# A change to a kernel

A Trainium2 kernel in raw Bass. Each change is traced through the code before it is run; then its result is given, and at the end why.

## The inputs

From the reference program:

~~~python
D_MODEL = 2048
BATCH = 1
SEQ = 256
DEPTH = 1
N_MIXERS = 2
N_A_LAYERS = (DEPTH + N_MIXERS - 1) // N_MIXERS
N_B_LAYERS = DEPTH // N_MIXERS
HGRN_EXPAND = 128
HGRN_HEADS = D_MODEL // HGRN_EXPAND
HGRN_KEY_DIM = HGRN_HEADS * HGRN_EXPAND
HGRN_HEAD_V = D_MODEL // HGRN_HEADS
CHUNK = 64
CONV_WIDTH = 3
FFN_DIM = 5632
EPS = 1e-6
HEAD_DIM = 128
SB_HEADS = D_MODEL // (2 * HEAD_DIM)
GDN_HEADS = D_MODEL // (2 * HEAD_DIM)
SB_WIDTH = SB_HEADS * HEAD_DIM
GDN_WIDTH = GDN_HEADS * HEAD_DIM
D_MIX = SB_WIDTH + GDN_WIDTH
N_IN = 3 * SB_WIDTH + 4 * GDN_WIDTH + 2 * GDN_HEADS
SB_BLOCK = 128
SHORT_CONV = 4
N_MEM = 256
X_HEADS = 4
X_HEAD_DIM = 128
X_WIDTH = X_HEADS * X_HEAD_DIM
D_FF = (11 * D_MODEL) // 4
FFN_CONV = 3
_drawn_inputs = setup_inputs
def setup_inputs(seed=0):
    out = dict(first_inputs(seed))
    for name, value in second_inputs(seed + 1).items():
        if name != "x":
            out[name + "_2"] = value
    return out
def setup_inputs(seed=0):
    import zlib
    import numpy as np
    out = dict(_drawn_inputs(seed))
    spreads = {}
    factors = {'hgrn_gnorm': 3.05,
     'norm_post_mix': 3.175,
     'norm_pre_ffn': 3.008,
     'norm_post_ffn': 4.327,
     'mix_norm_2': 5.502,
     'gdn_norm_2': 8.0,
     'xattn_norm_2': 8.0,
     'mem_norm_2': 8.0,
     'ffn_norm_2': 6.218,
     'ffn_conv_bias_2': 6.364,
     'final_norm_2': 2.807}
    for name, (base, spread) in spreads.items():
        noise = np.random.default_rng([zlib.crc32(name.encode()), seed]).standard_normal(out[name].shape)
        drawn = base * np.exp(spread * noise) if base else spread * noise
        out[name] = __import__('jax').numpy.asarray(drawn.astype(out[name].dtype))
    for name, factor in factors.items():
        out[name] = (out[name] * factor).astype(out[name].dtype)
    return out
~~~

## The kernel

This version passes the check below. Parts that the changes do not touch are left out, as marked.

~~~python
from contextlib import ExitStack
import numpy as np
import concourse.bass as bass
from concourse import mybir
F32 = mybir.dt.float32
F32R = mybir.dt.float32r
U8 = mybir.dt.uint8
ALU = mybir.AluOpType
ACT = mybir.ActivationFunctionType
AXX = mybir.AxisListType.X
P = 128
T = 256
D = 2048
DT = D // P
F = 5632
FT = F // P
EPS = 1e-6
HEADS = 16
SLOTS = 4
# ... lines 20 to 32 left out
DOWN_BLOCKS = F // 512
# ... lines 34 to 38 left out
BLOCK_AT, GROUP_AT, _b, _g = {}, {}, 0, 0
for _name, _n in STREAM:
    BLOCK_AT[_name], GROUP_AT[_name] = _b, _g
# ... lines 42 to 48 left out
        self.sem, self.names, self.n = sem, names, len(names)
    def count(self, name, turn=0):
        return self.n * turn + self.names.index(name) + 2
# ... lines 52 to 55 left out
        self.sem, self.names = sem, names
    def count(self, name):
        return self.names.index(name) + 1
# ... lines 59 to 71 left out
def build(nc, xT, memT, stream, tail, vecs, gates, consts, masks, outT):
    ctx = ExitStack()
    with ctx:
        def sb(name, shape, dt=F32, stack=None):
            return (stack or ctx).enter_context(nc.sbuf_tensor(name, shape, dt))
        def sem(name):
            return ctx.enter_context(nc.semaphore(name))
        raw = sb("raw", [P, SLOTS, BLK])
        wts = sb("wts", [P, 2, SLOTS, BLK], F32R)
        whi, wlo = wts[:, 0], wts[:, 1]
# ... lines 82 to 94 left out
        with ExitStack() as st:
            memr = sb("memr", [P, DT, T], F32, st)
# ... lines 97 to 171 left out
        with ExitStack() as st:
            acts = sb("acts", [P, FT, 2 * T], F32R, st)
# ... lines 174 to 177 left out
        acc = ctx.enter_context(nc.psum_tensor("acc", [P, 4, 512], F32))
        ps = ctx.enter_context(nc.psum_tensor("ps", [P, 4, 512], F32))
        raw_in = [sem(f"raw_in{b}") for b in range(SLOTS)]
        hi_ready = sem("hi_ready")
        lo_ready = sem("lo_ready")
        blk_used = sem("blk_used")
        half_out = sem("half_out")
        evac = sem("evac")
        chunk_done = sem("chunk_done")
        chunk_out = sem("chunk_out")
        const_in, mem_in, out_done = sem("const_in"), sem("mem_in"), sem("out_done")
# ... lines 189 to 194 left out
        nV += [f"n7_{w}" for w in ("add0", "add1", "add2", "lo0", "lo1", "lo2", "lo3")]
        norm_act = Steps(sem("norm_act"), nA)
        norm_vec = Steps(sem("norm_vec"), nV)
        norm_pe = Steps(sem("norm_pe"), nP)
        act_names = {
            "n1": "h0 h1 h2 hi0 hi1 hi2 hi3 sq0 sq1 sq2 sq3 sq4 sq5 sq6 sq7 r dg rr",
# ... lines 201 to 217 stand in the diff
        hg_act = Steps(sem("hg_act"), names("ad ao"))
        hg_act_in = Steps(sem("hg_act_in"), names("sig"))
        hg_vec_in = Steps(sem("hg_vec_in"), names("g f"))
        hg_pool = Steps(sem("hg_pool"), names("k0 k1 k2 k3 k4 k5 k6"))
        hg_act_out = Steps(sem("hg_act_out"), names("osq sqh oln or"))
        hg_vec = Steps(sem("hg_vec"), names(
            "q k qb qf ks w1 lo1 up1 c0 w2 lo2 up2 c1 w3 lo3 up3 c2 w4 lo4 up4 c3 w5 "
            "lo5 up5 c4 w6 lo6 up6 c5 lo7 up7 c6"))
        hg_vec_out = Steps(sem("hg_vec_out"), names("sql og os hi lo"))
        hg_pe = Steps(sem("hg_pe"), names("diag g0 g1 g2 g3 g4 g5 g6 l128"))
# ... lines 228 to 232 left out
        gt_vec = Steps(sem("gt_vec"), names("tll half sum a sp g cum tot bgc"))
        gt_pe = Steps(sem("gt_pe"), names("both lg cum"))
        sb_act = Steps(sem("sb_act"), names("abs e l sph w hi"))
        sb_vec = Steps(sem("sb_vec"), names("zm sp spl w0 w lo"))
        sb_pe = Steps(sem("sb_pe"), names("z cs o"))
        gd_act_in = Steps(sem("gd_act_in"), names("silu sqk"))
        gd_act = Steps(sem("gd_act"), names(
            "ln r qe dt sz y1 vb kbe ktl y2 y3 y4 y5 y6 u0 nw"))
        gd_act_out = Steps(sem("gd_act_out"), names("vn osq oln or"))
        gd_vec_in = Steps(sem("gd_vec_in"), names("q0 q1 q2 q3 k0 k1 k2 k3 gbm bbm v0 v1 v2 v3"))
        gd_vec = Steps(sem("gd_vec"), names(
            "d k q Tm TT nl0 nl tt0 at0 at qd t0 t1 tt1 t2 tt2 t3 tt3 t4 tt4 t5 tt5 tt6 S"))
        gd_pool = Steps(sem("gd_pool"), names("z1 z2 z3 z4 z5 z6"))
        gd_vec_out = Steps(sem("gd_vec_out"), names("og os hi lo"))
        gd_pe = Steps(sem("gd_pe"), names(
            "ssq rows kk y0 tr y1 z1 y2 z2 y3 z3 y4 z4 y5 z5 y6 z6 uw S"))
        gd_pe_out = Steps(sem("gd_pe_out"), names("vn o os"))
        xa_act = Steps(sem("xa_act"), names("e0 e1 t0 t1 hi0 hi1"))
        xa_vec = Steps(sem("xa_vec"), names("mx0 nmx0 mx1 nmx1 rs0 p0 rs1 p1 lo0 lo1"))
# ... lines 252 to 258 left out
        def at(lap, k):
            return lap + k // SLOTS, k % SLOTS
        def round_hi(act, lap, k):
            r, b = at(lap, k)
            act.wait_ge(raw_in[b], 16 * r + 16)
            act.wait_ge(blk_used, SLOTS * r + b + 1)
            nc.scalar.activation(whi[:, b, :], raw[:, b, :], ACT.Copy).then_inc(hi_ready, 1)
        def take_lo(dve, lap, k):
            r, b = at(lap, k)
            dve.wait_ge(hi_ready, SLOTS * r + b + 1)
            nc.vector.tensor_tensor(wlo[:, b, :], raw[:, b, :], whi[:, b, :].bitcast(F32),
                                    ALU.subtract).then_inc(lo_ready, 1)
        def copy_half(act, lap, k, group, par):
            r, b = at(lap, k)
            act.wait_ge(blk_used, SLOTS * r + b + 1 + SLOTS)
            act.wait_ge(evac, group + 1)
            nc.scalar.activation(half[:, par], acc[:, 2 * par:2 * par + 2, T:2 * T],
                                 ACT.Copy).then_inc(half_out, 1)
        def evacuate(dve, dest, group, par, wide):
            dve.wait_ge(half_out, group - wide + 1)
            nc.vector.tensor_tensor(dest, acc[:, 2 * par:2 * par + 2, 0:T], half[:, par],
# ... lines 280 to 285 left out
        def evacuate_scaled(dve, dest, group, par, wide, plain, norm):
            sum_halves(dve, group, par, wide, plain)
            dve.wait_ge(NA[norm].sem, NA[norm].count("rr"))
# ... lines 289 to 292 left out
        def evacuate_tokens(dve, dest, group, par, wide, norm):
            sum_halves(dve, group, par, wide, 0)
            dve.wait_ge(NA[norm].sem, NA[norm].count("r"))
# ... lines 296 to 301 left out
        def weigh_tokens(c, b, q, src, kt, par, start, stop):
# ... lines 303 to 305 left out
            return nc.tensor.matmul(acc[:, 2 * par + c, 0:T], src[:, kt, T + c * P:T + (c + 1) * P],
                                    whi[:, b, w], start=False, stop=stop)
        def multiply(pe, lap, k, group, par, src, kb, first, last, side=None, norm=None,
                     tokens=False):
            r, b = at(lap, k)
            if kb == first:
                pe.wait_ge(evac, group + 1)
            if norm == "n7":
                pe.wait_ge(norm_vec.sem, norm_vec.count(f"n7_lo{kb}"))
            elif norm in ("n3", "n5"):
                pe.wait_ge(NV[norm].sem, NV[norm].count(f"l{kb}0"))
            elif norm is not None:
                pe.wait_ge(NV[norm].sem, NV[norm].count(f"lo{kb}"))
            pe.wait_ge(lo_ready, SLOTS * r + b + 1 + SLOTS)
            for n in range(2):
                for q in range(4):
                    kt = 4 * kb + q
                    start, stop = kt == 4 * first, kt == 4 * last + 3
                    if norm in ("n3", "n5") and n == 0 and q:
                        pe.wait_ge(NV[norm].sem, NV[norm].count(f"l{kb}{q}" if q < 3 else f"lo{kb}"))
                    if tokens:
                        mm = weigh_tokens(n, b, q, src, kt, par, start, stop)
                        continue
                    c = q * 256 + n * P
                    nc.tensor.matmul(acc[:, 2 * par + n, :], whi[:, b, c:c + P], src[:, kt, :],
                                     start=start, stop=False)
                    mm = nc.tensor.matmul(acc[:, 2 * par + n, 0:T], wlo[:, b, c:c + P],
                                          src[:, kt, 0:T], start=False, stop=stop)
                if n == 1:
                    mm.then_inc(blk_used, 1)
                if side is not None:
                    next(side, None)
        def weigh_wide(pe, lap, k, group, par, src, kts, start, stop, marks, side):
            r, b = at(lap, k)
            pe.wait_ge(lo_ready, SLOTS * r + b + 2 + SLOTS)
            if start:
                pe.wait_ge(evac, group + 1)
            for c in range(2):
                out = acc[:, 2 * par + c, :].rearrange("p (s n) -> p s n", s=2)
                for q, kt in enumerate(kts):
                    w = slice(kt % 4 * 256, (kt % 4 + 1) * 256)
                    high, low = src[:, kt, c * P:(c + 1) * P], src[:, kt, T + c * P:T + (c + 1) * P]
                    nc.tensor.matmul(out, high, whi[:, b:b + 2, w], start=start and q == 0, stop=False)
                    nc.tensor.matmul(out, high, wlo[:, b:b + 2, w], start=False, stop=False)
                    mm = nc.tensor.matmul(out, low, whi[:, b:b + 2, w], start=False,
                                          stop=stop and q == len(kts) - 1)
                    if q == len(kts) - 1 and marks:
                        if c == 1:
                            mm.then_inc(blk_used, 2)
                        elif stop:
                            mm.then_inc(chunk_done, 1)
                    if side is not None and q % 2:
                        next(side, None)
        def wide_done(eng, lap, k, name, grp, c):
            if c == 0:
                eng.wait_ge(chunk_done, WIDE_AT[name] + grp + 1)
            else:
                r, b = at(lap, k)
                eng.wait_ge(blk_used, SLOTS * r + b + 1 + SLOTS)
        def wide_product(eng, what, name, src, kbs, phase, mid, end, side=None, ready=None, held=False):
            lap = BLOCK_AT[name] // SLOTS
            first = 24 if phase else 0
            for f in range(4):
                grp = f + (4 if phase else 0)
                group = GROUP_AT[name] + grp
# ... lines 371 to 376 stand in the diff
                            if ready is not None:
                                ready(eng, kb)
                            steps = side
                            if side is None:
                                steps = slots(4, mid(f)) if i == 0 and f else None
                            weigh_wide(eng, lap, k, group, group % 2, src, range(4 * kb, 4 * kb + 4),
                                       i == 0, i + 2 == 2 * len(kbs), True, steps)
                        continue
# ... lines 385 to 392 left out
                    if held and final and f == 3:
                        continue
                    if i % 2 and side is not None:
                        next(side, None)
                    begun = k == 0 and name in ("down1", "down2", "xo")
                    begun = begun or what == "dve" and name == "hgout" and k == 30
                    if lap * SLOTS + k + AHEAD < N_BLOCKS and not begun:
# ... lines 400 to 404 left out
        def last_sum(dve, c):
            n = NORMS.index("n12")
            dve.wait_ge(NA["n12"].sem, NA["n12"].count(f"sq3{c}"))
            nc.vector.scalar_tensor_tensor(rc[:, n, c:c + 1], ss2[:, n, 0, c:c + 1], D * EPS, sst[:, n, 3, c:c + 1],
                                           ALU.add, ALU.add).then_inc(NV["n12"].sem, 1)
            dve.wait_ge(NV["n12"].sem, NV["n12"].count(f"s{c}"))
            nc.vector.reciprocal(rc[:, n, c:c + 1], rc[:, n, c:c + 1]).then_inc(NV["n12"].sem, 1)
        def last_factor(act, c):
            act.wait_ge(NV["n12"].sem, NV["n12"].count(f"c{c}"))
            nc.scalar.activation(factor("n12", c), factor("n12", c), ACT.Sqrt, scale=float(D)).then_inc(NA["n12"].sem, 1)
# ... lines 415 to 437 stand in the diff
            part = memr[:, 4 * f:4 * f + 4, c * P:(c + 1) * P]
            nc.vector.tensor_tensor(part, part, ps[:, c, 0:P].unsqueeze(1).broadcast_to([P, 4, P]),
                                    ALU.mult).then_inc(NV["n12"].sem, 1)
        def last_scalar(act):
            through = square_sums(act, "n12", "down2", x)
            def end(f, lap, k, grp, c):
                if f < 3:
                    through(f, lap, k, grp, c)
                    return
                if c == 0:
                    act.wait_ge(chunk_out, WIDE_AT["down2"] + grp + 1)
# ... lines 449 to 456 stand in the diff
            def end(f, lap, k, grp, c):
                if f == 3 and c == 0:
                    dve.wait_ge(NA["n12"].sem, NA["n12"].count("sq2"))
                    nc.vector.tensor_tensor(ss2[:, n, 0], sst[:, n, 0], sst[:, n, 1], ALU.add).then_inc(NV["n12"].sem, 1)
                    dve.wait_ge(NV["n12"].sem, NV["n12"].count("p1"))
                    nc.vector.tensor_tensor(ss2[:, n, 0], ss2[:, n, 0], sst[:, n, 2], ALU.add).then_inc(NV["n12"].sem, 1)
                through(f, lap, k, grp, c)
# ... lines 464 to 469 stand in the diff
        def skip(f, lap, k, grp, c):
            pass
        def onto(dve, name):
            def end(f, lap, k, grp, c):
                par = (GROUP_AT[name] + grp) % 2
                wide_done(dve, lap, k, name, grp, c)
                if grp >= 4:
                    dve.wait_ge(evac, GROUP_AT[name] + f + 3)
                nc.vector.tensor_tensor(x[:, f, c], x[:, f, c], acc[:, 2 * par + c, :],
                                        ALU.add).then_inc(evac if c else chunk_out, 1)
            return end
        def square(act, s, f, c, src):
            n = NORMS.index(s)
            if f:
                last = {"n1": f"sq{2 * f + c - 2}", "n4": f"sq{f - 1}{c}"}
                act.wait_ge(NA[s].sem, NA[s].count(last.get(s, f"sq{f - 1}")))
            return nc.scalar.activation(half[:, c].rearrange("p a t -> p (a t)"), src, ACT.Square,
                                        accum_out=sst[:, n, f, c:c + 1])
        def square_sums(act, s, name, src):
            def end(f, lap, k, grp, c):
                if c == 0:
                    act.wait_ge(chunk_out, WIDE_AT[name] + grp + 1)
                else:
                    act.wait_ge(evac, GROUP_AT[name] + grp + 3)
                ins = square(act, s, f, c, src[:, f, c])
                if c == 1 or s == "n2" and f == 3:
                    ins.then_inc(NA[s].sem, 1)
# ... lines 497 to 499 left out
        def total(dve, s, last="sq3"):
            n = NORMS.index(s)
            dve.wait_ge(NA[s].sem, NA[s].count(last))
            nc.vector.tensor_tensor(ss2[:, n], sst[:, n, 0:2], sst[:, n, 2:4], ALU.add).then_inc(NV[s].sem, 1)
            dve.wait_ge(NV[s].sem, NV[s].count("s2"))
            nc.vector.scalar_tensor_tensor(rc[:, n], ss2[:, n, 0], D * EPS, ss2[:, n, 1], ALU.add,
                                           ALU.add).then_inc(NV[s].sem, 1)
            dve.wait_ge(NV[s].sem, NV[s].count("s1"))
            nc.vector.reciprocal(rc[:, n], rc[:, n]).then_inc(NV[s].sem, 1)
        def root(act, s):
            act.wait_ge(NV[s].sem, NV[s].count("rc"))
            nc.scalar.activation(factor(s), factor(s), ACT.Sqrt, scale=float(D)).then_inc(NA[s].sem, 1)
        def diagonal(act, s):
            act.wait_ge(NA[s].sem, NA[s].count("r"))
            for c in range(2):
                ins = nc.scalar.activation(lnr[:, c * P:(c + 1) * P], ident, ACT.Copy, scale=factor(s, c))
            ins.then_inc(NA[s].sem, 1)
        def broadcast(pe, s, bank):
            pe.wait_ge(NA[s].sem, NA[s].count("dg"))
# ... lines 519 to 521 left out
            mm.then_inc(NP[s].sem, 1)
        def row_factor(act, s, bank):
            act.wait_ge(NP[s].sem, NP[s].count("b"))
            nc.scalar.activation(rr[:], ps[:, bank, 0:T], ACT.Copy).then_inc(NA[s].sem, 1)
        def feature_rows(kt):
            return ps[:, kt // 2 % 4, kt % 2 * T:(kt % 2 + 1) * T]
        def turn_tensor(pe, s, f, ready):
            if f >= 2:
                if s == "n12":
                    pe.wait_ge(NA[s].sem, NA[s].count(f"hi{f - 2}"))
                else:
                    pe.wait_ge(NV[s].sem, NV[s].count(f"lo{f - 2}"))
            for c in range(2):
                ready(pe, f, c)
                for j in range(4):
                    mm = nc.tensor.transpose(feature_rows(4 * f + j)[:, c * P:(c + 1) * P],
                                             x[:, f, c, j * P:(j + 1) * P], ident)
                    if s in ("n3", "n5") and c == 1 and j == 1:
                        mm.then_inc(NP[s].sem, 1)
            mm.then_inc(NP[s].sem, 1)
        def turn_scalar(act, s, f, gain, dest):
            for kt in range(4 * f, 4 * f + 4):
                if kt % 2 == 0:
                    early = kt % 4 == 0 and s in ("n3", "n5")
                    act.wait_ge(NP[s].sem, NP[s].count(f"t{f}0" if early else f"t{f}"))
                g = VEC_AT[gain] + kt
                ins = nc.scalar.activation(dest[:, kt, 0:T], feature_rows(kt), ACT.Copy, scale=vec[:, g:g + 1])
                if kt % 4 == 3 or kt % 4 == 1 and s in ("n3", "n5"):
                    ins.then_inc(NA[s].sem, 1)
# ... lines 551 to 554 left out
        def turn_vector(dve, s, f, gain):
            fine = s in ("n3", "n5")
            for kt in range(4 * f, 4 * f + 4):
                if kt % 2 == 0:
                    dve.wait_ge(NA[s].sem, NA[s].count(f"h{f}" if fine and kt % 4 == 0 else f"hi{f}"))
                ins = low_part(kt, feature_rows(kt), gain)
                if fine or kt % 4 == 3:
                    ins.then_inc(NV[s].sem, 1)
        def added(name):
            def ready(pe, f, c):
# ... lines 565 to 567 left out
                else:
                    pe.wait_ge(evac, GROUP_AT[name] + grp + 3)
            return ready
        def renewed(s):
            return lambda pe, f, c: pe.wait_ge(NV[s].sem, NV[s].count(f"x{f}{c}"))
# ... lines 573 to 588 left out
        def tail_tensor(pe, s, name):
# ... lines 590 to 592 left out
            pe.wait_ge(NV[s].sem, NV[s].count("lo2"))
# ... lines 594 to 610 left out
        def keep_first(dve):
            def end(f, lap, k, grp, c):
                par = (GROUP_AT["hgout"] + grp) % 2
                wide_done(dve, lap, k, "hgout", grp, c)
                nc.vector.tensor_copy(mt[:, f, c], acc[:, 2 * par + c, :]).then_inc(evac if c else chunk_out, 1)
            return end
        def weigh_gain(dve, f, c):
            dve.wait_ge(grow_in, 1)
            dve.wait_ge(NA["n2"].sem, NA["n2"].count("sq30" if f == 3 and c == 0 else f"sq{f}"))
            ins = nc.vector.tensor_tensor(mt[:, f, c], mt[:, f, c], gains(f), ALU.mult)
            if c or f == 3:
                ins.then_inc(NV["n2"].sem, 1)
        def keep_second(dve):
# ... lines 624 to 628 left out
            def end(f, lap, k, grp, c):
                par = (GROUP_AT["hgout"] + grp) % 2
                wide_done(dve, lap, k, "hgout", grp, c)
                dve.wait_ge(evac, GROUP_AT["hgout"] + f + 3)
# ... lines 633 to 638 left out
        def keep_weighed(dve):
            def end(f, lap, k, grp, c):
# ... lines 641 to 643 left out
                dve.wait_ge(NA["n4"].sem, NA["n4"].count(f"sq{f}{c}"))
                if c and f == 3:
                    total(dve, "n4", "sq31")
                nc.vector.tensor_tensor(mt[:, f, c], acc[:, 2 * par + c, :], gains(f), ALU.mult).then_inc(evac if c else chunk_out, 1)
            return end
        def square_product(act):
            def end(f, lap, k, grp, c):
                par = (GROUP_AT["down1"] + grp) % 2
                wide_done(act, lap, k, "down1", grp, c)
                square(act, "n4", f, c, acc[:, 2 * par + c, :]).then_inc(NA["n4"].sem, 1)
# ... lines 654 to 656 left out
        def renew(dve, s, post, f):
            dve.wait_ge(NA[post].sem, NA[post].count("r"))
            if post == "n2":
                dve.wait_ge(NV[post].sem, NV[post].count(f"g{f}"))
            else:
                dve.wait_ge(evac, GROUP_AT["down1"] + f + 3)
            for c in range(2):
                nc.vector.scalar_tensor_tensor(x[:, f, c], mt[:, f, c], factor(post, c), x[:, f, c],
                                               ALU.mult, ALU.add).then_inc(NV[s].sem, 1)
        def passage_tensor(pe, s):
            turn_tensor(pe, s, 0, renewed(s))
        def opening_tensor(pe, s):
# ... lines 669 to 672 left out
            pe.wait_ge(NV[s].sem, NV[s].count("lo2"))
            broadcast(pe, s, 0)
            yield
        def refresh_scalar(act, s, f, gain):
            act.wait_ge(NV[s].sem, NV[s].count(f"x{f}0"))
            square(act, s, f, 0, x[:, f, 0])
            if s == "n3" and f == 1:
                act.wait_ge(NV["n2"].sem, NV["n2"].count("g3"))
            turn_scalar(act, s, f, gain, hs)
            act.wait_ge(NV[s].sem, NV[s].count(f"x{f}1"))
            square(act, s, f, 1, x[:, f, 1]).then_inc(NA[s].sem, 1)
# ... lines 684 to 715 left out
        def first_high(act, f):
            act.wait_ge(x_in[f], 16)
            for t in range(4 * f, 4 * f + 4):
                g = VEC_AT["pre_mix"] + t
                ins = nc.scalar.activation(hs[:, t, 0:T], xf[:, t, :], ACT.Copy, scale=vec[:, g:g + 1])
                if f == 0 or t == 4 * f + 3:
                    ins.then_inc(NA["n1"].sem, 1)
        def first_square(act, u):
            act.wait_ge(NV["n1"].sem, NV["n1"].count(f"xc{u}"))
            square(act, "n1", u // 2, u % 2, x[:, u // 2, u % 2]).then_inc(NA["n1"].sem, 1)
        def first_low(dve, f):
            if f:
                dve.wait_ge(NA["n1"].sem, NA["n1"].count(f"hi{f}"))
            for t in range(4 * f, 4 * f + 4):
                if f == 0:
                    dve.wait_ge(NA["n1"].sem, NA["n1"].count(f"h{t}" if t < 3 else "hi0"))
                ins = low_part(t, xf[:, t, :], "pre_mix")
            ins.then_inc(NV["n1"].sem, 1)
        def first_copy(dve, u):
            dve.wait_ge(NP["n1"].sem, NP["n1"].count(f"t{u}"))
            nc.vector.tensor_copy(x[:, u // 2, u % 2], ps[:, u % 4, :]).then_inc(NV["n1"].sem, 1)
        def first_turn(pe, u):
# ... lines 738 to 740 left out
            if u >= 4:
                pe.wait_ge(NV["n1"].sem, NV["n1"].count(f"xc{u - 4}"))
# ... lines 743 to 748 left out
            mm.then_inc(NP["n1"].sem, 1)
        def first_tensor(pe):
# ... lines 751 to 760 left out
            pe.wait_ge(NV["n1"].sem, NV["n1"].count("xc4"))
# ... lines 762 to 839 left out
            pe.wait_ge(gd_vec.sem, gd_vec.count("S", 3))
# ... lines 841 to 849 left out
        def memory_vector(dve):
            yield from pause(10)
            for k, (to, at_, last) in enumerate(((0, 4, 1), (8, 12, 3), (0, 8, 3))):
                dve.wait_ge(norm_act.sem, norm_act.count(f"n7_sq{last}"))
# ... lines 854 to 868 left out
        def product(eng, what, name, dest=None, src=None, side=None, norm=None):
            lap, g0 = BLOCK_AT[name] // SLOTS, GROUP_AT[name]
            for k in range(8):
                grp, kb = divmod(k, 4)
# ... lines 873 to 930 left out
        def hg_vector(dve, turn, par, last=False):
# ... lines 932 to 991 left out
        def hg_scalar_in(act, turn, par):
            yield from pause(16)
            act.wait_ge(evac, GROUP_AT["hg"] + 5 * turn + 3 + 3)
            nc.scalar.activation(sig[:], hin[:, par, 0:4], ACT.Sigmoid).then_inc(hg_act_in.sem, 1)
        def hg_scalar(act, turn, par, last=False):
            yield from pause(4)
            act.wait_ge(hg_pe.sem, hg_pe.count("diag", turn))
# ... lines 999 to 1012 left out
        def hg_tensor(pe, turn, par, last=False):
# ... lines 1014 to 1035 left out
            for d in range(2):
                for h in range(2):
                    b0, b1 = (2 * h + d) * P, (2 * h + 1 - d) * P
# ... lines 1039 to 1044 left out
        def hg_tensor_out(pe, turn, par, last=False):
# ... lines 1046 to 1048 left out
            pe.wait_ge(evac, GROUP_AT["hg"] + 5 * turn + 4 + 3)
# ... lines 1050 to 1061 left out
        def hg_stage(eng, what, turn_expr, par, side, norm=False):
            lap, g = BLOCK_AT["hg"] // SLOTS + 5 * turn_expr, GROUP_AT["hg"] + 5 * turn_expr
            for k in range(20):
                grp, kb = divmod(k, 4)
# ... lines 1066 to 1141 left out
        def gate_vector(dve):
# ... lines 1143 to 1147 left out
            dve.wait_ge(gt_pe.sem, gt_pe.count("both"))
# ... lines 1149 to 1154 left out
            dve.wait_ge(NA["n5"].sem, NA["n5"].count("r"))
# ... lines 1156 to 1163 left out
            dve.wait_ge(gt_vec.sem, gt_vec.count("sp"))
# ... lines 1165 to 1200 left out
        def mix_stage(eng, what, first, groups, dest, side):
            for k in range(4 * groups):
                grp, kb = divmod(k, 4)
# ... lines 1204 to 1222 left out
        def sb_tensor(pe, t, par):
            yield
            pe.wait_ge(evac, GROUP_AT["mix"] + 3 * t + 2 + 3)
# ... lines 1226 to 1253 left out
        def sb_scalar(act, t, par):
# ... lines 1255 to 1262 left out
            act.wait_ge(sb_vec.sem, sb_vec.count("sp", t))
# ... lines 1264 to 1348 left out
        def gd_vector(dve, t, par):
# ... lines 1350 to 1382 left out
            dve.wait_ge(gd_pe.sem, gd_pe.count("y0", t))
# ... lines 1384 to 1394 left out
            dve.wait_ge(gd_pe.sem, gd_pe.count("S", t))
# ... lines 1396 to 1430 left out
        def gd_scalar(act, t, par):
# ... lines 1432 to 1443 left out
            act.wait_ge(evac, GROUP_AT["mix"] + 12 + 4 * t + 3 + 3)
# ... lines 1445 to 1542 left out
            pe.wait_ge(gd_vec.sem, gd_vec.count("S", t))
# ... lines 1544 to 1587 left out
        def cross_tensor(pe):
            def scores(p):
                pe.wait_ge(evac, GROUP_AT["xq"] + p + 3)
# ... lines 1591 to 1595 left out
            def weights(p):
# ... lines 1597 to 1603 left out
            def outputs(p):
                pe.wait_ge(evac, GROUP_AT["xv"] + p + 3)
# ... lines 1606 to 1634 left out
        def cross_scalar(act):
# ... lines 1636 to 1642 left out
            def weights(p):
# ... lines 1644 to 1656 left out
        def cross_vector(dve):
# ... lines 1658 to 1665 left out
            def weights(p):
# ... lines 1667 to 1691 left out
            turn_tensor(pe, "n10", 0, added("xo"))
            for f in (2, 3):
                mid = slots(4, follow_tensor(pe, "n10", "xo")(f))
                weigh_wide(pe, lap, 2 * f, g + f, f % 2, xs, range(4), True, True, True, mid)
        def mlp(eng, what, which, opening):
            name, cname = ("up1", "conv1") if which == 0 else ("up2", "conv2")
            first = 1 + which
            va, aa = mlp_vec[which], mlp_act[which]
            lap0, g0 = BLOCK_AT[name] // SLOTS, GROUP_AT[name]
            if what == "dve":
                nc.vector.memset(cin[:, :, 0:first], 0.0).then_inc(pad_set[which], 1)
                if which == 0:
                    nc.vector.memset(cin[:, :, T + 1:T + 2], 0.0).then_inc(pad_set[which], 1)
            def pass_(i, side, begun):
                lap, g = lap0 + 2 * i, g0 + 2 * i
                for k in range(8):
                    part, kb = divmod(k, 4)
# ... lines 1709 to 1720 left out
                    elif what == "dve":
# ... lines 1722 to 1727 left out
                        if kb == 3:
                            evacuate_scaled(eng, cin[:, 2 * part:2 * part + 2, first:first + T], g + part,
                                            part, (8, 24)[which], 0, ("n3", "n10")[which])
                            eng.wait_ge(evac, g + part + 3)
# ... lines 1732 to 1734 left out
                            for tap in range(3):
                                for t in range(2):
                                    y, src = cy[:, 2 * part + t, :], cin[:, 2 * part + t, tap:tap + T]
                                    col = VEC_AT[cname] + (FT * part + 2 * i + t) * 4
# ... lines 1739 to 1747 left out
                    else:
                        multiply(eng, lap, k, g + part, part, hs, kb, 0, 3, side,
                                 norm=("n3", "n10")[which] if part == 0 else None)
                if what == "dve":
# ... lines 1752 to 1755 left out
                    dst = acts[:, bass.ds(2 * i, 2), :]
# ... lines 1757 to 1764 left out
        def down_ready(which):
            def ready(pe, kb):
                if kb in (0, DOWN_BLOCKS - 1):
                    back = 1 if kb else 2
                    pe.wait_ge(mlp_vec[which].sem, mlp_vec[which].count("lo", UP_GROUPS // 2 - back))
            return ready
        def stream_block(name, p):
# ... lines 1772 to 1774 left out
            elif name in ("down1", "down2"):
                f, i = divmod(p, 2 * DOWN_BLOCKS)
                p = (2 * f + i % 2) * DOWN_BLOCKS + i // 2
# ... lines 1778 to 1781 left out
            return BLOCK_AT[name] + p
        block = ctx.enter_context(nc.Block())
        @block.sync
        def _(sp):
            gains_end = VEC_AT["conv1"]
            def load(lap, b, source):
                sp.wait_ge(lo_ready, SLOTS * lap + b + 1)
                sp.dma_start(raw[:, b, :], stream[source]).then_inc(raw_in[b], 16)
            sp.dma_start(vec[:, 0:gains_end], vecs[:, 0:gains_end]).then_inc(const_in, 16)
            for f in range(4):
                sp.dma_start(xf[:, 4 * f:4 * f + 4, :], xT[:, 4 * f:4 * f + 4, :]).then_inc(x_in[f], 16)
                load(0, f, f)
            for name, count in STREAM:
                lap = BLOCK_AT[name] // SLOTS
                if name in ("hg", "up1", "mix", "up2"):
                    first = 1 if name == "hg" else 0
                    with sp.Fori(first, count // SLOTS) as i:
                        for b in range(SLOTS):
                            load(i + lap, b, SLOTS * (i + lap) + b)
# ... lines 1801 to 1816 stand in the diff
                act.sem_inc(s.sem, 1)
            nc.scalar.preload_act_table(ACT.Sqrt)
            act.wait_ge(const_in, 16)
            first_high(act, 0)
            round_hi(act, 0, 0)
            first_high(act, 1)
            round_hi(act, 0, 1)
# ... lines 1824 to 1830 left out
            wide_product(act, "act", "down1", acts, range(DOWN_BLOCKS), 0, nothing, square_product(act), held=True)
# ... lines 1832 to 1834 left out
            product(act, "act", "xk", side=tail_scalar(act, "n8", "xattn"))
            product(act, "act", "xq")
            product(act, "act", "xv", side=cross_scalar(act))
            round_hi(act, BLOCK_AT["xo"] // SLOTS, AHEAD)
            cross_outputs_scalar(act, 1)
            wide_product(act, "act", "xo", xs, (0,), 0, follow_scalar(act, "n10", "ffn2", hs),
                         square_sums(act, "n10", "xo", x))
            mlp(act, "act", 1, tail_scalar(act, "n10", "ffn2"))
# ... lines 1843 to 1852 stand in the diff
                dve.sem_inc(s.sem, 1)
            dve.sem_inc(lo_ready, SLOTS)
            dve.sem_inc(evac, 2)
            dve.wait_ge(const_in, 16)
            first_low(dve, 0)
            take_lo(dve, 0, 0)
            first_low(dve, 1)
# ... lines 1860 to 1867 left out
            wide_product(dve, "dve", "down1", acts, range(DOWN_BLOCKS), 0, nothing, keep_weighed(dve), held=True)
            passage_vector(dve, "n5", "n4", "mix", "mix")
            nc.vector.memset(gin[:, :, :, :, 0:3], 0.0).then_inc(gpad_set, 1)
            mix_all(dve, "dve", opening_vector(dve, "n5", "n4", "mix"), gate_vector(dve), sb_vector,
                    gd_vector_in, gd_vector, memory_vector)
            product(dve, "dve", "xk", kv, side=tail_vector(dve, "n8", "xattn"))
            product(dve, "dve", "xq", xq)
            product(dve, "dve", "xv", xvn, side=cross_vector(dve))
            take_lo(dve, BLOCK_AT["xo"] // SLOTS, AHEAD)
            cross_outputs_vector(dve, 1)
# ... lines 1878 to 1886 stand in the diff
        @block.tensor
        def _(pe):
            for s in (norm_pe, hg_pe, hg_pe_out, gt_pe, sb_pe, gd_pe, gd_pe_out, xa_pe):
                pe.sem_inc(s.sem, 1)
            pe.sem_inc(blk_used, SLOTS)
            pe.wait_ge(cst_in, 16)
            first_turn(pe, 0)
# ... lines 1894 to 1897 left out
            wide_product(pe, "pe", "down1", acts, range(DOWN_BLOCKS), 0, nothing, skip, ready=down_ready(0))
            passage_tensor(pe, "n5")
            mix_all(pe, "pe", opening_tensor(pe, "n5"), gate_tensor(pe), sb_tensor, lambda *a: pause(0), gd_tensor,
                    memory_tensor)
            product(pe, "pe", "xk", src=mems, side=tail_tensor(pe, "n8", "mixout"), norm="n7")
            product(pe, "pe", "xq", src=hs, norm="n8")
            side = cross_tensor(pe)
            product(pe, "pe", "xv", src=mems, side=slots(16, side))
            cross_out(pe, side)
# ... lines 1907 to 1913 stand in the diff
            pool.sem_inc(hg_pool.sem, 1)
            pool.sem_inc(gd_pool.sem, 1)
            pool.dma_start(cst[:], consts[:, 0:4 * P].rearrange("p (a b) -> p a b", a=4)).then_inc(cst_in, 16)
            pool.wait_ge(x_in[3], 16)
            pool.dma_start(KQ[:].rearrange("p a b -> p (a b)")[:, 0:LEVELS * P], masks).then_inc(mask_in, 16)
            taps = VEC_AT["conv1"]
# ... lines 1920 to 1926 left out
            for k, (name, gain) in enumerate((("hgout", "post_mix"), ("down1", "post_ffn"))):
                pool.wait_ge(evac, GROUP_AT[name] + 2)
                g = VEC_AT[gain]
                row = memr[0:1, 0:DT // 2, :].rearrange("p a t -> p (a t)")
                with nc.allow_non_contiguous_dma("one element of a gain at a time"):
# ... lines 1932 to 1934 left out
                pool.wait_ge(lo_ready, SLOTS + BLOCK_AT[name] + (22 if k == 0 else 10))
                nc.gpsimd.partition_broadcast(grow, row).then_inc(grow_in, 1)
            pool.wait_ge(evac, GROUP_AT["down1"] + 3 + 3)
# ... lines 1938 to 1940 left out
            for t in range(4):
                if t == 3:
                    pool.wait_ge(evac, GROUP_AT["mix"] + 27 + 3)
                    pool.dma_start(memr[:], memT).then_inc(mem_in, 16)
# ... lines 1945 to 1952 left out
def tiles(a):
# ... lines 1954 to 1963 left out
def lay_out(i):
# ... lines 1965 to 1992 left out
    at = np.arange(P)
# ... lines 1994 to 2000 left out
    for lv in range(LEVELS):
        h = 64 >> lv
        low = (at // h % 2 == 0)
# ... lines 2004 to 2019 left out
    out = nc.dram_tensor("outT", (P, DT, T), F32, kind="ExternalOutput").ap()
# ... lines 2021 to 2023 left out
~~~

## The check

Each version is built for the chip and then run in the instruction-level simulator with its race detector on. The run must end, and the outputs must be finite and agree with the reference within bounds. A version can fail by a data race, a semaphore race, a deadlock, NaN or inf, wrong values, a read of memory that it has not written, or a refusal by the build. The simulator fills memory that was never written with NaN and refuses most reads of bytes that still belong to an earlier tile.

## Change 1, to the kernel above

~~~diff
--- before.py
+++ after.py
@@ -201,17 +201,17 @@
             "n2": "sq0 sq1 sq2 sq30 sq3 r", "n4": "sq00 sq01 sq10 sq11 sq20 sq21 sq30 sq31 r",
             "n3": "h0 hi0 sq0 h1 hi1 sq1 h2 hi2 sq2 h3 hi3 sq3 r dg rr", "n5": "h0 hi0 sq0 h1 hi1 sq1 h2 hi2 sq2 h3 hi3 sq3 r dg rr",
             "n8": "sq0 hi0 sq1 hi1 sq2 hi2 sq3 hi3 r dg rr", "n10": "sq0 hi0 sq1 hi1 sq2 hi2 sq3 hi3 r dg rr",
-            "n12": "sq0 hi0 sq1 hi1 sq2 hi2 sq30 r0 dg0 sq31 r1 dg1 hi30 hi31"}
+            "n12": "sq0 hi0 sq1 hi1 sq2 hi2 sq30 r0 dg0 hi30 sq31 r1 dg1 hi31"}
         vec_names = {
             "n1": "lo0 lo1 lo2 lo3 xc0 xc1 xc2 xc3 xc4 xc5 xc6 xc7 s2 s1 rc",
             "n2": "g0 g1 s2 s1 rc g2 g30 g3", "n4": "s2 s1 rc",
             "n3": "x00 x01 x10 x11 l00 l01 l02 lo0 x20 x21 l10 l11 l12 lo1 x30 x31 l20 l21 l22 lo2 l30 l31 l32 lo3 s2 s1 rc",
             "n5": "x00 x01 x10 x11 l00 l01 l02 lo0 x20 x21 l10 l11 l12 lo1 x30 x31 l20 l21 l22 lo2 l30 l31 l32 lo3 s2 s1 rc",
             "n8": "lo0 lo1 lo2 s2 s1 rc lo3", "n10": "lo0 lo1 lo2 s2 s1 rc lo3",
-            "n12": "p1 p2 s0 c0 o00 s1 c1 o01 o02 o10 o11 o12"}
+            "n12": "p1 p2 s0 c0 o00 o01 s1 c1 o02 o10 o11 o12"}
         pe_names = {
             "n1": "t0 t1 t2 t3 t4 t5 t6 t7 b", "n3": "t00 t0 t10 t1 t20 t2 t30 t3 b", "n5": "t00 t0 t10 t1 t20 t2 t30 t3 b",
-            "n8": "t0 t1 t2 t3 b", "n10": "t0 t1 t2 t3 b", "n12": "t0 t1 t2 b0 y0 b1 y1"}
+            "n8": "t0 t1 t2 t3 b", "n10": "t0 t1 t2 t3 b", "n12": "t0 t1 t2 b0 y0 b1 y10 y1"}
         NA = {n: Marks(sem(f"act_{n}"), names(t)) for n, t in act_names.items()}
         NV = {n: Marks(sem(f"vec_{n}"), names(t)) for n, t in vec_names.items()}
         NP = {n: Marks(sem(f"pe_{n}"), names(t)) for n, t in pe_names.items()}
@@ -371,6 +371,8 @@
                 for i in range(2 * len(kbs)):
                     k = first + 2 * len(kbs) * f + i
                     final = i == 2 * len(kbs) - 1
+                    if what == "pe" and name == "down2" and f == 3 and i >= 18:
+                        continue
                     if what == "pe":
                         if i % 2 == 0:
                             kb = kbs[i // 2]
@@ -415,23 +417,57 @@
             act.wait_ge(NA["n12"].sem, NA["n12"].count(f"r{c}"))
             nc.scalar.activation(lnr[:, c * P:(c + 1) * P], ident, ACT.Copy,
                                  scale=factor("n12", c)).then_inc(NA["n12"].sem, 1)
+        def last_pairs(pe):
+            lap, first, (r, b) = BLOCK_AT["down2"] // SLOTS, 6 * DOWN_BLOCKS + 18, (0, 0)
+            par = (GROUP_AT["down2"] + 3) % 2
+            pairs = ((first, 9), (first + 2, 10))
+            def tiles_of(kb, c, b, terms, last):
+                out = acc[:, 2 * par + c, :].rearrange("p (s n) -> p s n", s=2)
+                for q in range(4):
+                    w, kt = slice(q * 256, (q + 1) * 256), 4 * kb + q
+                    for term in terms:
+                        t0 = (T if term == "low" else 0) + c * P
+                        weights = wlo if term == "rest" else whi
+                        mm = nc.tensor.matmul(out, acts[:, kt, t0:t0 + P], weights[:, b:b + 2, w], start=False,
+                                              stop=last and q == 3 and term == terms[-1])
+                    if c == 1 and kb == 10 and q == 0:
+                        last_products(pe, 0)
+                return mm
+            for c in range(2):
+                for k, kb in pairs:
+                    r, b = at(lap, k)
+                    if c == 0 and kb == 10:
+                        pe.wait_ge(hi_ready, SLOTS * r + b + 2)
+                        tiles_of(kb, c, b, ("high", "low"), False)
+                        pe.wait_ge(lo_ready, SLOTS * r + b + 2 + SLOTS)
+                        tiles_of(kb, c, b, ("rest",), True).then_inc(chunk_done, 1)
+                        continue
+                    if c == 0:
+                        pe.wait_ge(lo_ready, SLOTS * r + b + 2 + SLOTS)
+                    mm = tiles_of(kb, c, b, ("high", "rest", "low"), kb == 10)
+                    if c == 1:
+                        mm.then_inc(blk_used, 2)
+        def last_rows(c, j):
+            return ps[:, 3 if c and j < 2 else 2, j * P:(j + 1) * P]
         def last_products(pe, c):
             pe.wait_ge(NA["n12"].sem, NA["n12"].count(f"dg{c}"))
             pe.wait_ge(NA["n12"].sem, NA["n12"].count("hi2"))
             diag = lnr[:, c * P:(c + 1) * P]
             nc.tensor.matmul(ps[:, c, 0:P], ones, diag, start=True, stop=True).then_inc(NP["n12"].sem, 1)
+            if c:
+                pe.wait_ge(NA["n12"].sem, NA["n12"].count("hi30"))
             for j in range(4):
-                mm = nc.tensor.matmul(ps[:, 2 + c, j * P:(j + 1) * P], x[:, 3, c, j * P:(j + 1) * P], diag,
-                                      start=True, stop=True)
-            mm.then_inc(NP["n12"].sem, 1)
-        def last_copies(act, c, tiles):
-            act.wait_ge(NP["n12"].sem, NP["n12"].count(f"y{c}"))
-            for j in tiles:
+                mm = nc.tensor.matmul(last_rows(c, j), x[:, 3, c, j * P:(j + 1) * P], diag, start=True, stop=True)
+                if j == 3 or c and j == 1:
+                    mm.then_inc(NP["n12"].sem, 1)
+        def last_copies(act, c):
+            for j in range(4):
+                if j % 2 == 0:
+                    act.wait_ge(NP["n12"].sem, NP["n12"].count("y10" if c and j == 0 else f"y{c}"))
                 g = VEC_AT["final"] + 12 + j
-                ins = nc.scalar.activation(memr[:, 12 + j, c * P:(c + 1) * P], ps[:, 2 + c, j * P:(j + 1) * P],
+                ins = nc.scalar.activation(memr[:, 12 + j, c * P:(c + 1) * P], last_rows(c, j),
                                            ACT.Copy, scale=vec[:, g:g + 1])
-            if 3 in tiles:
-                ins.then_inc(NA["n12"].sem, 1)
+            ins.then_inc(NA["n12"].sem, 1)
         def last_multiply(dve, c, f):
             dve.wait_ge(NP["n12"].sem, NP["n12"].count(f"b{c}"))
             dve.wait_ge(NA["n12"].sem, NA["n12"].count(f"hi{f}"))
@@ -449,8 +485,8 @@
                 else:
                     act.wait_ge(evac, GROUP_AT["down2"] + grp + 3)
                 square(act, "n12", f, c, x[:, f, c]).then_inc(NA["n12"].sem, 1)
-                if c == 0:
-                    last_factor(act, 0)
+                last_factor(act, c)
+                last_copies(act, c)
             return end
         def last_vector(dve):
             n, through = NORMS.index("n12"), onto(dve, "down2")
@@ -464,6 +500,8 @@
                 if f == 3 and c == 0:
                     dve.wait_ge(NV["n12"].sem, NV["n12"].count("p2"))
                     last_sum(dve, 0)
+                    last_multiply(dve, 0, 0)
+                    last_multiply(dve, 0, 1)
             return end
         def nothing(f):
             yield
@@ -1801,16 +1839,14 @@
                 else:
                     for p in range(count):
                         load(lap + p // SLOTS, p % SLOTS, stream_block(name, p))
-            for c in range(2):
-                for f in range(2):
+            for c, f in ((0, 0), (0, 1), (0, 3), (0, 2), (1, 0), (1, 1), (1, 2)):
+                if f == 3:
+                    sp.wait_ge(NA["n12"].sem, NA["n12"].count("hi30"))
+                else:
                     sp.wait_ge(NV["n12"].sem, NV["n12"].count(f"o{c}{f}"))
-                    part = memr[:, 4 * f:4 * f + 4, c * P:(c + 1) * P]
-                    sp.dma_start(outT[:, 4 * f:4 * f + 4, c * P:(c + 1) * P], part).then_inc(out_done, 16)
-            sp.wait_ge(NV["n12"].sem, NV["n12"].count("o12"))
-            sp.dma_start(outT[:, 8:12, :], memr[:, 8:12, :]).then_inc(out_done, 16)
-            sp.wait_ge(NA["n12"].sem, NA["n12"].count("hi31"))
-            sp.dma_start(outT[:, 12:16, :], memr[:, 12:16, :]).then_inc(out_done, 16)
-            sp.wait_ge(out_done, 96)
+                part = memr[:, 4 * f:4 * f + 4, c * P:(c + 1) * P]
+                sp.dma_start(outT[:, 4 * f:4 * f + 4, c * P:(c + 1) * P], part).then_inc(out_done, 16)
+            sp.wait_ge(out_done, 128)
         @block.scalar
         def _(act):
             for s in (norm_act, hg_act_in, hg_act, hg_act_out, *mlp_act, gt_act, sb_act, gd_act_in, gd_act, gd_act_out, xa_act):
@@ -1843,10 +1879,8 @@
             nc.scalar.preload_act_table(ACT.Sqrt)
             wide_product(act, "act", "down2", acts, range(DOWN_BLOCKS), 0,
                          follow_scalar(act, "n12", "final", memr), last_scalar(act))
-            last_copies(act, 0, (0, 1))
-            last_factor(act, 1)
-            last_copies(act, 0, (2, 3))
-            last_copies(act, 1, range(4))
+            act.wait_ge(NA["n12"].sem, NA["n12"].count("hi31"))
+            act.dma_start(outT[:, 12:16, P:T], memr[:, 12:16, P:T]).then_inc(out_done, 16)
         @block.vector
         def _(dve):
             for s in (norm_vec, hg_vec_in, hg_vec, hg_vec_out, *mlp_vec, gt_vec, sb_vec, gd_vec_in, gd_vec, gd_vec_out, xa_vec):
@@ -1878,9 +1912,7 @@
             wide_product(dve, "dve", "xo", xs, (0,), 0, follow_vector(dve, "n10", "ffn2"), onto(dve, "xo"))
             mlp(dve, "dve", 1, tail_vector(dve, "n10", "ffn2"))
             wide_product(dve, "dve", "down2", acts, range(DOWN_BLOCKS), 0, nothing, last_vector(dve))
-            last_multiply(dve, 0, 0)
             last_sum(dve, 1)
-            last_multiply(dve, 0, 1)
             last_multiply(dve, 0, 2)
             for f in range(3):
                 last_multiply(dve, 1, f)
@@ -1907,7 +1939,7 @@
             mlp(pe, "pe", 1, tail_tensor(pe, "n10", "xo"))
             wide_product(pe, "pe", "down2", acts, range(DOWN_BLOCKS), 0, follow_tensor(pe, "n12", "down2"), skip,
                          ready=down_ready(1))
-            last_products(pe, 0)
+            last_pairs(pe)
             last_products(pe, 1)
         @block.gpsimd
         def _(pool):
~~~

### Trace

1. Hunks in order.
- Names: n12 marks reordered for ScalarE (hi30 before sq31), VectorE (o01 before s1) and TensorE (new y10).
- `wide_product`: TensorE skips i >= 18 of down2, f = 3.
- New `last_pairs` (acc banks, whi/wlo, hi_ready, lo_ready, chunk_done, blk_used) and `last_rows`; `last_products` and `last_copies` rewritten (ps banks 0 to 3).
- `last_scalar`: factor and copies for both c inside `end`.
- `last_vector`: `last_multiply(0,0)` and `(0,1)` inside `end`.
- SP: seven output DMAs, wait 128. ScalarE tail: one output DMA. VectorE and TensorE tails adapted.

2. Marks count index + 1, so the emission order must equal the list.
- ScalarE, f = 3, c = 0: square (sq30 = 7), Sqrt (r0 = 8), diagonal (dg0 = 9), copies with one increment at the end (hi30 = 10). For c = 1: sq31 = 11, r1 = 12, dg1 = 13, hi31 = 14. This is the list.
- VectorE: p1, p2, then s0, c0, o00, o01 in `end`; after the product s1, c1, o02, o10, o11, o12. This is the list.
- TensorE: `if j == 3 or c and j == 1` gives b0, y0 for c = 0 and b1, y10, y1 for c = 1. This is the list.

3. Does `last_pairs` cover exactly what was skipped? DOWN_BLOCKS is 5632/512 = 11, so 2*11 = 22 blocks per f. Skipped i = 18..21 are k = 66+18 = 84..87, kb 9 and 10. `first = 6 * DOWN_BLOCKS + 18` = 84, with pairs (84, 9) and (86, 10). k%4 gives b = 0 and 2, so `b:b+2` stays inside four slots. kt reaches 43 of 44.
The terms match `weigh_wide`: high × whi, high × wlo (t0 = c*P for "rest"), low × whi (t0 = T + c*P). `par = (GROUP_AT["down2"] + 3) % 2` equals the earlier `group % 2`. Start is False, continuing the group opened at i = 0. Stop falls on the last "rest" for c = 0 and on the last "low" for c = 1. The sum is complete.

4. What else did the skip drop? `ready(eng, kb)` for kb = 10 waits on mlp_vec, but f = 0 already met that wait at i = 20 on the same engine, and nothing rewrites acts afterwards in the printed code. The interleaved `mid` steps run only at i == 0. The evac wait is at `start`, also i = 0. Nothing needed is lost.

5. Are hi and lo ready at each read? For k = 86, 4r+b+2 = 4r+4 is the count `take_lo` needs for b = 3, so both whi blocks are rounded before "high" and "low". "rest" then waits lo_ready at 4r+2+2+4, the same formula as `weigh_wide`. kb 9 waits lo_ready at 4r+2+4 before any read. For c = 1 TensorE has already passed these waits. `round_hi` of block 87 needs blk_used for slots through block 83, given by i = 16. No later lap overwrites whi if down2 ends the stream; in any case blk_used is still given only after c = 1, the last reader.

6. Counts seen by consumers: chunk_done once after c = 0, as before; blk_used 2 + 2 after c = 1. `wide_done` for c = 1 waits 4r+3+1+4 if k is the final 87, the total after the second pair. The lines calling `end` are left out; the total given by TensorE is unchanged.

7. Can the new call inside the pair deadlock? TensorE stops at c = 1, kb = 10, q = 0 in `last_products(pe, 0)` for dg0 and hi2. Chain: chunk_done was already given; VectorE adds c = 0 and gives chunk_out; ScalarE squares (sq30); VectorE gives s0, c0; ScalarE gives r0, dg0. None of these needs the unfinished c = 1.
Then VectorE waits for b0 in `last_multiply(0,0)`, and ScalarE for y0. TensorE gives both without another wait on them, then finishes c = 1 and increments blk_used. VectorE adds c = 1 (evac), ScalarE gives sq31 and waits c1, and VectorE reaches `last_sum(dve, 1)`, which needs sq31 only. No cycle.
Could a blocked ScalarE still owe a `round_hi` for 84..87? In the passing version its c = 0 end already waited on chunk_out, which required the c = 0 products of block 87 and hence its rounding and low part. That dependency is unchanged, so the roundings come earlier in its program, and VectorE's `take_lo` likewise.

8. PSUM. While TensorE runs c = 1 in acc bank 2*par+1, VectorE reads bank 2*par. `last_products(0)` writes ps 0 and ps 2. These were last used by transposes for f = 2 (kt 8..11, banks 0 and 1) and f = 1 (banks 2 and 3), both evacuated by the awaited hi2. Its start flag clears bits only in ps banks, because the Trainium skill's PSUM page makes the zero region the bank holding the output; the open acc group keeps its bits.
After b0 VectorE reads bank 0 while TensorE fills bank 2. After y0 ScalarE reads bank 2 while TensorE is back in acc.

9. c = 1 shares bank 2 for j = 2, 3. Could TensorE write it while ScalarE still reads c = 0? `pe.wait_ge(... "hi30")` follows the last of those copies. b1 goes to bank 1 while VectorE may still read bank 0 for o02. j = 0, 1 go to bank 3, marked y10. ScalarE reads bank 3 while TensorE writes bank 2, and waits y1 before reading bank 2. Different banks do not collide.

10. Order of x and lnr: x[:,3,0] is added before chunk_out, which ScalarE awaited before dg0; x[:,3,1] similarly through evac before dg1. The two halves of lnr are disjoint. rc column 1 is written by VectorE and read by ScalarE only after c1, column 0 after c0.

11. Outputs. SP's seven pairs plus ScalarE's (1, 3) cover all eight (c, f) tiles once; 8*16 = 128, so the final wait needs every increment and no partial mix can meet it. Rows 12..15, columns 0:128 go out after hi30; ScalarE later writes columns 128:256, other bytes. VectorE's o marks cover rows 0..11. ScalarE's own DMA waits hi31 instead of trusting queue order. hi31 sits on the last of four copies; the PSUM page calls ScalarE's queue strict FIFO. A DMA from ScalarE is a legal HWDGE issue, plain and without a cast. SP's wait on hi30 ahead of o02 blocks nobody, since all loads precede it.

12. Build legality: `last_pairs` calls `last_products`, defined later but bound before the call. Operands are the F32R slices `weigh_wide` uses, with the same rearranged output of 512 columns, one bank. The fp32 products between them have their own groups. No new allocation appears.

13. Nothing found fails. The riskiest new access is the reuse of ps bank 2 for c = 1, closed by the hi30 wait; next is the call inside the open accumulation group, closed by its separate banks and the acyclic chain of step 7. The residual doubt is the hidden `end` dispatch. The forecast is that the version passes.

Verdict before the run: it passes the check (chance of passing: 90 in 100).

### Result

The version passed the check.

## Why change 1 passed

A near version failed with a data race:

~~~text
PsumBankConflict: PSUM bank conflict (core 0): Activation READ(ps) and the earlier PE WRITE(ps) both use PSUM bank 6, partitions 0-31, and nothing orders them: the earlier instruction is PE instruction #14414 and engine Activation is only synchronized with PE instructions through #14411.
Prior Instruction I-17967 :  PE Matmult out=[dt.float32@ps_set+1408:[[2048, 128], [1, 128]]] in=[dt.float32@lnr_set:[[256, 128], [1, 128]], dt.float32@x_set+3456:[[4096, 128], [1, 128]]] start_tensor_calc=True stop_tensor_calc=True tile_size=(128, 128) tile_position=(0, 0)  update:S[pe_n12]++1
[cut]
~~~

From that version to this one:

~~~diff
--- before.py
+++ after.py
@@ -212,5 +212,5 @@
         pe_names = {
             "n1": "t0 t1 t2 t3 t4 t5 t6 t7 b", "n3": "t00 t0 t10 t1 t20 t2 t30 t3 b", "n5": "t00 t0 t10 t1 t20 t2 t30 t3 b",
-            "n8": "t0 t1 t2 t3 b", "n10": "t0 t1 t2 t3 b", "n12": "t0 t1 t2 b0 y00 y01 y02 y03 b1 y10 y11 y12 y13"}
+            "n8": "t0 t1 t2 t3 b", "n10": "t0 t1 t2 t3 b", "n12": "t0 t1 t2 b0 y0 b1 y10 y1"}
         NA = {n: Marks(sem(f"act_{n}"), names(t)) for n, t in act_names.items()}
         NV = {n: Marks(sem(f"vec_{n}"), names(t)) for n, t in vec_names.items()}
@@ -448,4 +448,6 @@
                     if c == 1:
                         mm.then_inc(blk_used, 2)
+        def last_rows(c, j):
+            return ps[:, 3 if c and j < 2 else 2, j * P:(j + 1) * P]
         def last_products(pe, c):
             pe.wait_ge(NA["n12"].sem, NA["n12"].count(f"dg{c}"))
@@ -453,12 +455,16 @@
             diag = lnr[:, c * P:(c + 1) * P]
             nc.tensor.matmul(ps[:, c, 0:P], ones, diag, start=True, stop=True).then_inc(NP["n12"].sem, 1)
+            if c:
+                pe.wait_ge(NA["n12"].sem, NA["n12"].count("hi30"))
             for j in range(4):
-                nc.tensor.matmul(ps[:, 2 + c, j * P:(j + 1) * P], x[:, 3, c, j * P:(j + 1) * P], diag,
-                                 start=True, stop=True).then_inc(NP["n12"].sem, 1)
+                mm = nc.tensor.matmul(last_rows(c, j), x[:, 3, c, j * P:(j + 1) * P], diag, start=True, stop=True)
+                if j == 3 or c and j == 1:
+                    mm.then_inc(NP["n12"].sem, 1)
         def last_copies(act, c):
             for j in range(4):
-                act.wait_ge(NP["n12"].sem, NP["n12"].count(f"y{c}{j}"))
+                if j % 2 == 0:
+                    act.wait_ge(NP["n12"].sem, NP["n12"].count("y10" if c and j == 0 else f"y{c}"))
                 g = VEC_AT["final"] + 12 + j
-                ins = nc.scalar.activation(memr[:, 12 + j, c * P:(c + 1) * P], ps[:, 2 + c, j * P:(j + 1) * P],
+                ins = nc.scalar.activation(memr[:, 12 + j, c * P:(c + 1) * P], last_rows(c, j),
                                            ACT.Copy, scale=vec[:, g:g + 1])
             ins.then_inc(NA["n12"].sem, 1)
~~~

The easiest place to break is ps bank 2, where ScalarE's `last_copies` follows TensorE's `last_products`. The near version incremented after every tile and ScalarE waited on `y{c}{j}`, so the copy of one tile could start while TensorE still wrote later tiles into the same bank.

The message shows this for c = 0. The output `ps_set+1408` is 2*512 + 384, hence ps bank 2, j = 3; `x_set+3456` is 3*1024 + 384, the same tile. ScalarE was synchronized only through #14411, three instructions before #14414, so the reader is likely the j = 0 copy. Bank 6 is ps bank 2 after the four acc banks.

This version marks y0 only at `if j == 3 or c and j == 1`, so all four c = 0 writes precede the first read. For c = 1, `last_rows` puts j = 0, 1 in bank 3, and y10 lets ScalarE read there while TensorE writes j = 2, 3 in bank 2. That reuse must follow hi30, the mark on the last c = 0 copy. The earlier wait on dg1 already ensures this, since dg1 is count 13 and hi30 count 10 on the same semaphore, so the explicit `pe.wait_ge(NA["n12"].sem, NA["n12"].count("hi30"))` is redundant; dropping it is not run.

The message and the Trainium skill's PSUM page give the rule: two engines need order per bank and quadrant, even at disjoint columns. On a chip the page expects `PSUM_COLLISION`.

The trace in hindsight. The forecast was right. Steps 8 and 9 decided it: "After y0 ScalarE reads bank 2 while TensorE is back in acc", and the c = 1 split between banks 3 and 2. They ruled out, for this version, the kind of conflict that the near version's run reports. Step 13 is wrong to say that the hi30 wait closes the reuse of bank 2, and step 9 rests on the same wait: the wait on dg1 at the top of `last_products` already closes it. Recounted: 22 blocks per f, k = 84..87, kt up to 43, eight DMAs of 16 making 128, and the n12 mark orders agree. Steps 6 and 7 leaned on the left-out lines that call `end`; the pass settles for the simulator that this dispatch causes no deadlock. It settles nothing for the chip.

To carry over. When a change lets ScalarE copy tiles out of PSUM earlier, check that the awaited mark follows every TensorE write to that whole bank, not just the tile read, and that reuse of the bank waits for the last copy.
